# A change to a kernel

A Trainium2 kernel in Tile. Each change is traced through the code before it is run; then its result is given, and at the end why.

## The inputs

From the reference program:

~~~python
D_MODEL = 1024
BATCH = 1
SEQ = 256
DEPTH = 2
CHUNK = 64
Q_BLOCK = 128
N_MIXERS = 3
N_HEADS = 16
HEAD_DIM = D_MODEL // N_HEADS
INNER = N_HEADS * HEAD_DIM
IDX_HEADS = 8
IDX_DIM = 64
TOPK_MAX = 256
DIFF_HEADS = N_HEADS // 2
DIFF_DIM = HEAD_DIM
ROPE_THETA = 10000.0
LN_EPS = 1e-5
RMS_EPS = 1e-5
ALPHA = (2.0 * DEPTH) ** 0.25
BETA = (8.0 * DEPTH) ** -0.25
A_IN = 4 * INNER + IDX_HEADS * IDX_DIM + IDX_HEADS + IDX_DIM
B_IN = 4 * INNER
C_IN = 4 * INNER
N_MEM = 256
GRID_W = 64
EPS = 1e-6
FOURIER_GROUPS = 4
FOURIER_GROUP_DIM = D_MODEL // 8
FOURIER_WIDTH = FOURIER_GROUPS * FOURIER_GROUP_DIM
NA_HEADS = 4
NA_HEAD_DIM = D_MODEL // 8
NA_WIDTH = NA_HEADS * NA_HEAD_DIM
NA_KH = 8
NA_KW = 16
AB_IN_WIDTH = FOURIER_WIDTH + 3 * NA_WIDTH
AB_OUT_WIDTH = FOURIER_WIDTH + NA_WIDTH
CONV_WIDTH = 3
XA_HEADS = 4
XA_HEAD_DIM = D_MODEL // XA_HEADS
D_FF = 2 * D_MODEL
N_EVEN = (DEPTH + 1) // 2
N_ODD = DEPTH // 2
_drawn_inputs = setup_inputs
def setup_inputs(seed=0):
    out = dict(first_inputs(seed))
    for name, value in second_inputs(seed + 1).items():
        if name != "x":
            out[name + "_2"] = value
    return out
def setup_inputs(seed=0):
    import zlib
    import numpy as np
    out = dict(_drawn_inputs(seed))
    spreads = {}
    factors = {'rpb_2': 8.0, 'xa_norm_g_2': 3.354, 'ffn_conv_b_2': 3.534}
    for name, (base, spread) in spreads.items():
        noise = np.random.default_rng([zlib.crc32(name.encode()), seed]).standard_normal(out[name].shape)
        drawn = base * np.exp(spread * noise) if base else spread * noise
        out[name] = __import__('jax').numpy.asarray(drawn.astype(out[name].dtype))
    for name, factor in factors.items():
        out[name] = (out[name] * factor).astype(out[name].dtype)
    return out
~~~

## The kernel

This version passes the check below.

~~~python
from contextlib import ExitStack
import numpy as np
import concourse.bass as bass
import concourse.tile as tile
from concourse import mybir
from concourse._compat import with_exitstack
F32 = mybir.dt.float32
F32R = mybir.dt.float32r
AF = mybir.ActivationFunctionType
OP = mybir.AluOpType
AX = mybir.AxisListType
S = 256
D = 1024
KT = D // 128
HEADS = 16
ALPHA = 4.0 ** 0.25
NEG = -1e30
OUT_OF_REACH = -3.0e38
TAKEN = -3.3e38
COLS = {}
_n = 0
for _name, _w in (("mem", 8), ("mix0", 8), ("mix1", 8), ("xa0", 8), ("xa1", 8), ("ffn0", 8), ("ffn1", 8),
                  ("conv_c", 24), ("conv_w0", 48), ("conv_w1", 48), ("conv_b0", 16), ("conv_b1", 16)):
    COLS[_name] = (_n, _w)
    _n += _w
N_COLS = _n
CUTS = {"w_in_a": ((0, 3072, 512, 4), (3072, 4096, 256, 8), (4096, 4680, 584, 2)),
        "w_in_b": ((0, 2048, 256, 8), (2048, 3072, 512, 4), (3072, 4096, 256, 8)),
        "w_in_ab": ((0, 1536, 256, 8), (1536, 2048, 512, 4)),
        "w_in_c": ((0, 3072, 256, 8),)}
for _n in ("w_out_a", "w_out_b", "w_out_ab", "w_out_c", "xa_wo0", "xa_wo1"):
    CUTS[_n] = ((0, D, 512, 4),)
for _i in range(2):
    CUTS[f"xa_wq{_i}"] = ((0, D, 256, 8),)
    CUTS[f"xa_wkv{_i}"] = ((0, 2 * D, 256, 8),)
    CUTS[f"ffn_w_up{_i}"] = ((0, 4096, 256, 8),)
    CUTS[f"ffn_w_down{_i}"] = ((0, D, 512, 4),)
def pieces_of(name, rows):
    at, res = 0, {}
    for c0, c1, n, k in CUTS[name]:
        for c in range(c0, c1, n):
            for k0 in range(0, rows // 128, k):
                res[name, k0, k, c, c + n] = at
                at += 128 * k * n
    return res
@with_exitstack
def kernel_body(ctx: ExitStack, tc: tile.TileContext, I, out, dbg=None):
    nc = tc.nc
    V, A, T, G = nc.vector, nc.scalar, nc.tensor, nc.gpsimd
    const = ctx.enter_context(tc.tile_pool(name="const", bufs=1))
    hpool = ctx.enter_context(tc.tile_pool(name="hpool", bufs=1))
    big = ctx.enter_context(tc.tile_pool(name="big", bufs=11))
    wrp = ctx.enter_context(tc.tile_pool(name="wrp", bufs=3))
    whp = ctx.enter_context(tc.tile_pool(name="whp", bufs=6))
    wlp = ctx.enter_context(tc.tile_pool(name="wlp", bufs=6))
    sm = ctx.enter_context(tc.tile_pool(name="sm", bufs=3))
    tiny = ctx.enter_context(tc.tile_pool(name="tiny", bufs=6))
    psum = ctx.enter_context(tc.tile_pool(name="psum", bufs=1, space=bass.MemoryType.PSUM))
    ctx.enter_context(tc.manual_schedule(engines={mybir.EngineType.PE}))
    def b8(name, shape, dt=F32):
        return big.tile(shape, dt, tag="b8", name=name)
    def ps_proj(shape):
        return psum.tile(shape, F32, tag="pj", name="pj", bufs=4)
    def ps_logit(shape):
        return psum.tile(shape, F32, tag="lg", name="lg", bufs=2)
    def ps_trans(shape):
        return psum.tile(shape, F32, tag="tp", name="tp", bufs=1)
    def ps_out(shape):
        return psum.tile(shape, F32, tag="po", name="po", bufs=1)
    def s1(name, shape, dt=F32):
        return sm.tile(shape, dt, tag="s1", name=name, bufs=3)
    def s15(name, shape, dt=F32):
        return sm.tile(shape, dt, tag="s15", name=name, bufs=6)
    def s2(name, shape, dt=F32):
        return sm.tile(shape, dt, tag="s2", name=name, bufs=6)
    def s25(name, shape, dt=F32):
        return sm.tile(shape, dt, tag="s25", name=name, bufs=2)
    h = hpool.tile([128, 2, D], F32, name="h")
    xr = I["x"].rearrange("(t p) d -> p t d", p=128)
    def load_x(t):
        for c in range(2):
            nc.sync.dma_start(h[:, t, c * 512:c * 512 + 512], xr[:, t, c * 512:c * 512 + 512])
    load_x(0)
    ident = const.tile([128, 128], F32, name="ident")
    nc.scalar.dma_start(ident, I["ident"])
    rope = const.tile([128, 2, 2, 2, 32], F32, name="rope")
    nc.scalar.dma_start(rope, I["rope"].rearrange("(t p) a b c -> p t a b c", p=128))
    cols = const.tile([128, N_COLS], F32, name="cols")
    nc.scalar.dma_start(cols, I["cols"])
    bmask = const.tile([128, 128], F32, name="bmask")
    nc.scalar.dma_start(bmask, I["bmask"])
    half = const.tile([128, 1], F32, name="half")
    V.memset(half, -0.5)
    ones = const.tile([128, 256], F32, name="ones")
    V.memset(ones, 1.0)
    def col(name, i):
        o, w = COLS[name]
        return cols[:, o + i:o + i + 1]
    offsets = {}
    def wview(key):
        name, k0, k, c0, c1 = key
        if name not in offsets:
            offsets[name] = pieces_of(name, 2048 if "down" in name else D)
        n = k * (c1 - c0)
        at = offsets[name][key]
        return I[name][at:at + 128 * n].rearrange("(p k n) -> p k n", p=128, k=k)
    loaded = {}
    hold = []
    def load(key, parts=1):
        if key is None or key in loaded:
            return
        name, k0, k, c0, c1 = key
        n = c1 - c0
        raw = wrp.tile([128, k, n], F32, tag="wr", name="wr")
        for a in range(0, k, k // parts):
            nc.sync.dma_start(raw[:, a:a + k // parts], wview(key)[:, a:a + k // parts])
        step = k // 2
        hs, ls = [], []
        with ExitStack() as behind:
            for ins in hold:
                behind.enter_context(tc.issue_after(ins.ins))
            for a in range(0, k, step):
                hi = whp.tile([128, step, n], F32R, tag="wh", name="wh")
                lo = wlp.tile([128, step, n], F32R, tag="wl", name="wl")
                A.activation(hi, raw[:, a:a + step], AF.Copy)
                V.tensor_tensor(lo, raw[:, a:a + step], hi.bitcast(F32), OP.subtract)
                hs.append(hi)
                ls.append(lo)
        every = slice(None)
        loaded[key] = ((lambda i, cs=every: hs[i // step][:, i % step, cs]),
                       (lambda i, cs=every: ls[i // step][:, i % step, cs]))
    def weight(key):
        load(key)
        return loaded.pop(key)
    def split(hi, lo, src):
        a = A.activation(hi, src, AF.Copy)
        return a, V.tensor_tensor(lo, src, hi.bitcast(F32), OP.subtract)
    class Unit:
        def __init__(self, cost, go, key=None, label=None):
            self.cost, self.go, self.key, self.label = cost, go, key, label
    def ahead(units, i, then):
        for u in units[i + 1:]:
            if u.key is not None:
                return load(u.key)
        load(then)
    def first_key(units):
        return next((u.key for u in units if u.key is not None), None)
    def run(units, then=None):
        for i, u in enumerate(units):
            load(u.key)
            ahead(units, i, then)
            u.go()
    def weave(main, *lanes, pace=0, window=2, then=None):
        now, seen = 0.0, {}
        pos = [[0] * len(jobs) for jobs in lanes]
        ready = [[0.0] * len(jobs) for jobs in lanes]
        last0 = [-1e9] * len(lanes)
        def due(n, j):
            jobs, at = lanes[n], pos[n]
            i = at[j]
            if i == len(jobs[j]) or (j and at[j - 1] <= i and at[j - 1] < len(jobs[j - 1])):
                return None
            if i == 0 and j >= window and at[j - window] < 2 and len(jobs[j - window]) > 1:
                return None
            f, c, d, lab = jobs[j][i]
            if lab is not None and lab not in seen:
                return None
            r = ready[n][j] + d
            if lab is not None:
                r = max(r, seen[lab] + 1500)
            if i == 0:
                r = max(r, last0[n] + pace)
            return r
        def step(force=False):
            nonlocal now
            best = None
            for n, jobs in enumerate(lanes):
                for j in range(len(jobs)):
                    r = due(n, j)
                    if r is not None and (force or r <= now):
                        key = (r,) if force else (-pos[n][j], r)
                        if best is None or key < best[0]:
                            best = (key, n, j, r)
            if best is None:
                return False
            _, n, j, r = best
            f, c, d, lab = lanes[n][j][pos[n][j]]
            f()
            now = max(now, r)
            if pos[n][j] == 0:
                last0[n] = now
            now += c
            pos[n][j] += 1
            ready[n][j] = now
            return True
        for i, u in enumerate(main):
            load(u.key)
            ahead(main, i, then)
            u.go()
            now += u.cost
            if u.label is not None:
                seen[u.label] = now
            step()
        while step(True):
            pass
    def label(units, name):
        units[-1].label = name
        return units
    def product(o, a, b, first, last):
        T.matmul(o, a[0], b[0], start=first, stop=False)
        T.matmul(o, a[1], b[0], start=False, stop=False)
        T.matmul(o, a[0], b[1], start=False, stop=last)
    def proj_t(name, n0, xT, evac):
        xh, xl = xT
        st = {}
        key = (name, 0, KT, n0, n0 + 256)
        def begin():
            st["w"] = weight(key)
            st["ps"] = ps_proj([128, 2, 256])
        def part(f, ks, lo):
            fs = slice(f * 128, f * 128 + 128)
            (wh, wl), ps = st["w"], st["ps"]
            for k in ks:
                if lo:
                    T.matmul(ps[:, f], wl(k, fs), xh[:, k], start=False, stop=(k == KT - 1))
                else:
                    T.matmul(ps[:, f], wh(k, fs), xh[:, k], start=(k == 0), stop=False)
                    T.matmul(ps[:, f], wh(k, fs), xl[:, k], start=False, stop=False)
        def unit(i):
            f, j = divmod(i, 3)
            def go():
                if i == 0:
                    begin()
                part(f, range(KT) if j == 2 else range(4 * j, 4 * j + 4), j == 2)
                if i == 5:
                    evac(st["ps"])
            return go
        return [Unit(870, unit(i), key if i == 0 else None) for i in range(6)]
    def proj_x(name, pieces, xT, evac, kc=4):
        xh, xl = xT
        c0, c1 = pieces[0][0], pieces[-1][1]
        st = {}
        def unit(k0, t, pi, j):
            a, b = pieces[pi]
            cs = slice(a - c0, b - c0)
            ts = slice(t * 128, t * 128 + 128)
            begin = t == 0 and pi == 0 and j == 0
            key = (name, k0, kc, c0, c1)
            def go():
                if begin:
                    if k0 == 0:
                        st["b"] = [[ps_proj([128, d - c]) for (c, d) in pieces] for _ in range(2)]
                    st["w"] = weight(key)
                wh, wl = st["w"]
                o = st["b"][t][pi]
                hk = kc // 2
                for k in range(kc) if j == 2 else range(j * hk, j * hk + hk):
                    if j < 2:
                        T.matmul(o, xh[:, k0 + k, ts], wh(k, cs), start=(k0 + k == 0), stop=False)
                        T.matmul(o, xl[:, k0 + k, ts], wh(k, cs), start=False, stop=False)
                    else:
                        T.matmul(o, xh[:, k0 + k, ts], wl(k, cs), start=False, stop=(k0 + k == KT - 1))
                if k0 + kc == KT and pi == len(pieces) - 1 and j == 2:
                    evac(t, st["b"][t])
            return Unit(kc * (b - a) * 0.422, go, key if begin else None)
        return [unit(k0, t, pi, j) for k0 in range(0, KT, kc) for t in range(2) for pi in range(len(pieces)) for j in range(3)]
    def proj_out(wname, xT, groups):
        xh, xl = xT
        st = {"b": {}, "w": {}}
        res = []
        for gi, k0 in enumerate(groups):
            first, end = gi == 0, gi == len(groups) - 1
            order = [(t, c) for t in range(2) for c in range(2)] if end else [(t, c) for c in range(2) for t in range(2)]
            def unit(t, c, j, k0=k0, first=first, end=end):
                ts = slice(t * 128, t * 128 + 128)
                key = (wname, k0, 4, c * 512, c * 512 + 512) if t == 0 and j == 0 else None
                def go():
                    if key:
                        st["w"][c] = weight(key)
                    if first and j == 0:
                        st["b"][t, c] = ps_proj([128, 512])
                    wh, wl = st["w"][c]
                    o = st["b"][t, c]
                    for k in range(4) if j == 2 else range(2 * j, 2 * j + 2):
                        if j == 2:
                            T.matmul(o, xh(k0 + k, ts), wl(k), start=False, stop=(end and k == 3))
                        else:
                            T.matmul(o, xh(k0 + k, ts), wh(k), start=(first and k == 0), stop=False)
                            T.matmul(o, xl(k0 + k, ts), wh(k), start=False, stop=False)
                return Unit(860, go, key)
            res.append([unit(t, c, j) for t, c in order for j in range(3)])
        return res, st["b"]
    def power(var):
        r = tiny.tile([128, 1], F32, name="rstd")
        G.tensor_tensor(r, var, half, OP.pow)
        return r
    def sumsq(src, ssq, c):
        junk = s2("junk", [128, 512])
        return A.activation(junk, src[:, c * 512:c * 512 + 512], AF.Square, scale=1.0 / 32.0, accum_out=ssq[:, c:c + 1])
    def rms_r(ssq):
        v = tiny.tile([128, 1], F32, name="ms")
        V.tensor_scalar(v, ssq[:, 0:1], ssq[:, 1:2], 1e-6, op0=OP.add, op1=OP.add)
        return power(v)
    def trans_half(xT, s, t, q, gname):
        xh, xl = xT
        ts = slice(t * 128, t * 128 + 128)
        ps = ps_logit([128, 4, 128])
        for i in range(4):
            k = 4 * q + i
            T.transpose(ps[:, i], s[:, k * 128:k * 128 + 128], ident)
        if gname is None:
            ks = slice(4 * q, 4 * q + 4)
            ends = split(xh[:, ks, ts], xl[:, ks, ts], ps)
        else:
            for i in range(4):
                k = 4 * q + i
                a = A.activation(xh[:, k, ts], ps[:, i], AF.Copy, scale=col(gname, k))
                v = V.scalar_tensor_tensor(xl[:, k, ts], ps[:, i], col(gname, k), xh[:, k, ts].bitcast(F32),
                                           op0=OP.mult, op1=OP.subtract)
            ends = (a, v)
        return ends
    def new_xT():
        return b8("xh", [128, KT, 256], F32R), b8("xl", [128, KT, 256], F32R)
    def add_rms(bank, t, gname=None):
        ssq = tiny.tile([128, 2], F32, name="ssq")
        for c in range(2):
            cs = slice(c * 512, c * 512 + 512)
            V.tensor_tensor(h[:, t, cs], bank[t, c], h[:, t, cs], OP.add)
            q = sumsq(h[:, t], ssq, c)
        return rms_r(ssq), q
    def scaled(dst, src, r):
        for c in range(2):
            cs = slice(c * 512, c * 512 + 512)
            i = V.tensor_scalar(dst[:, cs], src[:, cs], r, None, op0=OP.mult)
        return i
    def add_ln(bank, t, layer, gb):
        st = tiny.tile([128, 2, 6], F32, name="bnst")
        for c in range(2):
            cs = slice(c * 512, c * 512 + 512)
            V.scalar_tensor_tensor(h[:, t, cs], h[:, t, cs], ALPHA, bank[t, c], op0=OP.mult, op1=OP.add)
            V.bn_stats(st[:, c], h[:, t, cs])
        mv = tiny.tile([128, 2], F32, name="mv")
        V.bn_aggr(mv, st)
        ve = tiny.tile([128, 1], F32, name="ms")
        V.tensor_scalar(ve, mv[:, 1:2], 1e-5, None, op0=OP.add)
        r = power(ve)
        for c in range(2):
            cs = slice(c * 512, c * 512 + 512)
            V.scalar_tensor_tensor(h[:, t, cs], h[:, t, cs], mv[:, 0:1], gb[:, 0, cs], op0=OP.subtract, op1=OP.mult)
            i = V.scalar_tensor_tensor(h[:, t, cs], h[:, t, cs], r, gb[:, 1, cs], op0=OP.mult, op1=OP.add)
        return i
    def ln_params(layer):
        gb = b8("lngb", [128, 2, D])
        for i, nm in enumerate(("ln_g", "ln_b")):
            src = I[nm]
            nc.scalar.dma_start(gb[:, i], bass.AP(tensor=src.tensor, offset=src.offset + layer * D, ap=[[0, 128], [1, D]]))
        return gb
    def boundary(last, bank, gname, fill, then, ln=None):
        xT = new_xT()
        gb = ln_params(ln) if ln is not None else None
        xn = b8("xn", [128, 2, D]) if gname is not None else None
        src = {}
        nxt, then = then, first_key(fill) or then
        def norm(t):
            if ln is not None:
                i = add_ln(bank, t, ln, gb)
                if gname is None:
                    src[t] = h[:, t]
                    return [i]
                ssq = tiny.tile([128, 2], F32, name="ssq")
                for c in range(2):
                    q = sumsq(h[:, t], ssq, c)
                r = rms_r(ssq)
            else:
                r, q = add_rms(bank, t)
            src[t] = xn[:, t]
            return [scaled(xn[:, t], h[:, t], r), q]
        def transposes(t):
            for q in range(2):
                ends = trans_half(xT, src[t], t, q, gname)
            return ends
        run(last[:6], then)
        hold[:] = norm(0)
        if ln is None:
            run(last[6:10])
            transposes(0)
            run(last[10:])
            hold[:] = norm(1)
            cut = min(5, len(fill))
            run(fill[:cut], first_key(fill[cut:]) or nxt)
        else:
            run(last[6:])
            hold[:] = norm(1)
            first, cut = len(fill) // 3, (5 * len(fill)) // 6
            run(fill[:first], first_key(fill[first:]) or nxt)
            transposes(0)
            run(fill[first:cut], first_key(fill[cut:]) or nxt)
        ends = transposes(1)
        run(fill[cut:], nxt)
        hold[:] = ends
        return xT
    def dump(n):
        if dbg is not None and dbg == n:
            nc.sync.dma_start(out.rearrange("(t p) d -> p t d", p=128), h)
            return True
        return False
    KV = {}
    def memory():
        mem = b8("mem", [128, 2, D])
        nc.sync.dma_start(mem, I["mem"].rearrange("(t p) d -> p t d", p=128))
        xT = KV["m"] = (b8("mh", [128, KT, 256], F32R), b8("ml", [128, KT, 256], F32R))
        steps = []
        for t in range(2):
            ssq = tiny.tile([128, 2], F32, name="ssq")
            for c in range(2):
                sumsq(mem[:, t], ssq, c)
            s = mem[:, t]
            scaled(s, s, rms_r(ssq))
            for q in range(2):
                steps.append((lambda s=s, t=t, q=q: trans_half(xT, s, t, q, "mem"), 450, 20000 if not steps else 4000, None))
        return steps
    def kv_units(layer):
        w = f"xa_wkv{layer}"
        def lazily(us, parts, shape, dt):
            f = us[0].go
            def first():
                for nm in parts:
                    KV[layer, nm] = b8(nm, shape, dt)
                f()
            us[0].go = first
            return us
        us = []
        for i in range(4):
            def evac(ps, i=i):
                split(KV[layer, "kh"][:, 2 * i:2 * i + 2], KV[layer, "kl"][:, 2 * i:2 * i + 2], ps)
            us.append(proj_t(w, i * 256, KV["m"], evac))
        vs = []
        for i in range(4):
            def evac(t, bk, i=i):
                A.activation(KV[layer, "v"][:, t, i * 256:i * 256 + 256], bk[0], AF.Copy)
            vs.append(proj_x(w, [(D + i * 256, D + i * 256 + 256)], KV["m"], evac, kc=KT))
        lazily(us[0], ("kh", "kl"), [128, KT, 256], F32R)
        lazily(vs[0], ("v",), [128, 2, D], F32)
        return vs[:2] + us + vs[2:] if layer else vs + us
    filler = []
    def fill(n):
        return sum((filler.pop(0) for _ in range(min(n, len(filler)))), [])
    def rotate(dst, ps, t, nh):
        v = ps.rearrange("p (h a d) -> p h a d", a=2, d=32)
        tmp = s2("ropet", [128, nh, 2, 32])
        c = rope[:, t, 0][:, None].to_broadcast([128, nh, 2, 32])
        s = rope[:, t, 1][:, None].to_broadcast([128, nh, 2, 32])
        d = dst.rearrange("p (h a d) -> p h a d", a=2, d=32)
        V.tensor_tensor(d, v, c, OP.mult)
        V.tensor_tensor(tmp, v[:, :, ::-1], s, OP.mult)
        V.tensor_tensor(d, d, tmp, OP.add)
    def heads_T(dstT, f0, src, t, nf, bank=ps_trans):
        ps = bank([128, nf, 128])
        for i in range(nf):
            T.transpose(ps[:, i], src[:, i * 128:i * 128 + 128], ident)
        A.activation(dstT[:, f0:f0 + nf, t * 128:t * 128 + 128], ps, AF.Copy)
    SEGS = ((0, 0, 128), (1, 128, 256))
    def head_steps(weights_of, qT, kT, v, sg, gate, oh, ol):
        st = {}
        def logits(hd):
            pb, f = (hd % 2) * 64, hd // 2
            ps = ps_logit([128, 384])
            T.matmul(ps[:, 0:128], qT[pb:pb + 64, f, 0:128], kT[pb:pb + 64, f, 0:128], start=True, stop=True)
            T.matmul(ps[:, 128:384], qT[pb:pb + 64, f, 128:256], kT[pb:pb + 64, f, 0:256], start=True, stop=True)
            st["P", hd] = weights_of(ps)
        def trans(hd):
            P = st.pop(("P", hd))
            pt_ps = ps_trans([128, 384])
            for i in range(3):
                T.transpose(pt_ps[:, i * 128:i * 128 + 128], P[:, i * 128:i * 128 + 128], ident)
            pt = st["pt", hd] = s15("pt", [128, 384])
            A.activation(pt, pt_ps, AF.Copy)
        def values(hd):
            pt = st.pop(("pt", hd))
            if hd % 2 == 0:
                st["po"] = ps_out([128, 256])
            po = st["po"]
            pb, f = (hd % 2) * 64, hd // 2
            hs = slice(hd * 64, hd * 64 + 64)
            T.matmul(po[pb:pb + 64, 0:256], v[:, 0, hs], pt[:, 0:256], start=True, stop=False)
            T.matmul(po[pb:pb + 64, 128:256], v[:, 1, hs], pt[:, 256:384], start=False, stop=True)
            if hd % 2 == 1:
                og = s1("og", [128, 256])
                if gate == 1.0:
                    V.tensor_tensor(og, po, sg[:, f], OP.mult)
                else:
                    V.scalar_tensor_tensor(og, po, gate, sg[:, f], op0=OP.mult, op1=OP.mult)
                split(oh[:, f], ol[:, f], og)
        return logits, trans, values
    def chains(steps, heads, after, after_v, costs, wait):
        logits, trans, values = steps
        return [[(lambda i=i: logits(i), costs[0], 0, after(i)), (lambda i=i: trans(i), costs[1], wait, None),
                 (lambda i=i: values(i), costs[2], 2500, after_v(i))] for i in range(heads)]
    def layer_a(xT):
        w = "w_in_a"
        qiT = b8("qiT", [128, 4, 256])
        kiT = s1("kiT", [128, 256])
        wi = const.tile([128, 2, 8], F32, name="wi")
        irots = {}
        def idx_evac(t, bk):
            raw = s25("iraw", [128, 584])
            A.activation(raw[:, :292], bk[0], AF.Copy)
            A.activation(raw[:, 292:], bk[1], AF.Copy)
            V.tensor_scalar(wi[:, t], raw[:, 512:520], 8.0 ** -0.5, None, op0=OP.mult)
            rot = irots[t] = s25("irot", [128, 640])
            rotate(rot[:, :512], raw[:, :512], t, 8)
            rotate(rot[:, 512:576], raw[:, 520:584], t, 1)
            V.tensor_copy(rot[:, 576:640], rot[:, 512:576])
        def idx_T(t):
            heads_T(qiT, 0, irots[t][:, :512], t, 4)
            heads_T(kiT[:, None], 0, irots[t][:, 512:640], t, 1, ps_logit)
        mask = const.tile([128, 384], F32, name="amask")
        acc = mask
        def score(hd):
            pb, f = (hd % 2) * 64, hd // 2
            ps = ps_logit([128, 384])
            for t, o, n in SEGS:
                T.matmul(ps[:, o:o + n], qiT[pb:pb + 64, f, t * 128:t * 128 + 128], kiT[pb:pb + 64, 0:n], start=True, stop=True)
            rel = s15("lgs", [128, 384])
            A.activation(rel, ps, AF.Relu, scale=0.125)
            for t, o, n in SEGS:
                if hd == 0:
                    V.tensor_scalar(acc[:, o:o + n], rel[:, o:o + n], wi[:, t, 0:1], None, op0=OP.mult)
                else:
                    V.scalar_tensor_tensor(acc[:, o:o + n], rel[:, o:o + n], wi[:, t, hd:hd + 1], acc[:, o:o + n],
                                           op0=OP.mult, op1=OP.add)
            if hd == 7:
                V.memset(acc[0:64, 64:128], OUT_OF_REACH)
                V.memset(acc[0:64, 128 + 192:128 + 256], OUT_OF_REACH)
                for r in range(8):
                    for t, o, n in SEGS:
                        m8 = tiny.tile([128, 8], F32, name="m8")
                        V.max(m8, acc[:, o:o + n])
                        V.match_replace(acc[:, o:o + n], m8, acc[:, o:o + n], TAKEN)
                V.tensor_scalar(mask, acc, TAKEN, NEG, op0=OP.is_gt, op1=OP.mult)
        qT = b8("qT", [128, KT, 256])
        kT = b8("kT", [128, KT, 256])
        v = b8("v", [128, 2, D])
        sg = b8("sg", [128, KT, 256])
        oh = b8("oh", [128, KT, 256], F32R)
        ol = b8("ol", [128, KT, 256], F32R)
        rots = {}
        def qk_half(nm, base, c):
            def evac(t, bk):
                rot = rots[nm, c, t] = s2("rot", [128, 512])
                rotate(rot, bk[0], t, 8)
            return proj_x(w, [(base + c * 512, base + c * 512 + 512)], xT, evac)
        def qk_T(nm, c, units):
            dst = qT if nm == "q" else kT
            tr = [Unit(440, lambda t=t: heads_T(dst, 4 * c, rots.pop((nm, c, t)), t, 4)) for t in range(2)]
            return units[:6] + [tr[0]] + units[6:8] + label([tr[1]], (nm, c)) + units[8:]
        def v_half(c):
            def evac(t, bk):
                A.activation(v[:, t, c * 512:c * 512 + 512], bk[0], AF.Copy)
            return proj_x(w, [(2048 + c * 512, 2048 + c * 512 + 512)], xT, evac)
        def g_piece(i):
            def evac(ps):
                e = s2("sige", [128, 2, 256])
                A.activation(e, ps, AF.Tanh, scale=0.5)
                V.scalar_tensor_tensor(sg[:, 2 * i:2 * i + 2], e, 1.0, ps, op0=OP.add, op1=OP.mult)
            return label(proj_t(w, 3072 + i * 256, xT, evac), ("g", i))
        def weights_of(ps):
            lg = s15("lgs", [128, 384])
            mx = tiny.tile([128, 2], F32, name="mx")
            for t, o, n in SEGS:
                V.tensor_tensor_reduce(out=lg[:, o:o + n], in0=ps[:, o:o + n], in1=mask[:, o:o + n], scale=1.0,
                                       scalar=-3e38, op0=OP.add, op1=OP.max, accum_out=mx[:, t:t + 1])
            nm = tiny.tile([128, 2], F32, name="nm")
            V.tensor_scalar(nm, mx, -0.125, None, op0=OP.mult)
            P = s15("P", [128, 384])
            sums = tiny.tile([128, 2], F32, name="sums")
            for t, o, n in SEGS:
                A.activation(P[:, o:o + n], lg[:, o:o + n], AF.Exp, bias=nm[:, t:t + 1], scale=0.125,
                             accum_out=sums[:, t:t + 1])
            rec = tiny.tile([128, 2], F32, name="rec")
            V.reciprocal(rec, sums)
            for t, o, n in SEGS:
                V.tensor_scalar(P[:, o:o + n], P[:, o:o + n], rec[:, t:t + 1], None, op0=OP.mult)
            return P
        early = g_piece(0) + g_piece(1) + v_half(0) + qk_half("k", 1024, 0) + qk_T("k", 0, qk_half("q", 0, 0))
        idx = proj_x(w, [(4096, 4388), (4388, 4680)], xT, idx_evac, kc=2)
        for t in range(2):
            for q in range(2):
                trans_half(xT, h[:, t], t, q, None)
            run(idx[6 * t:6 * t + 6], first_key(idx[12:]))
        run(idx[12:], first_key(early))
        jobs = [[(lambda t=t: idx_T(t), 550, 8500 + 1000 * t, None)] for t in range(2)] + [[(lambda i=i: score(i), 650, 1500 if i == 0 else 0, None)] for i in range(8)]
        weave(early, jobs, then=(w, 0, 4, 1536, 2048))
        groups, bank = proj_out("w_out_a", (lambda k, ts: oh[:, k, ts], lambda k, ts: ol[:, k, ts]), (0, 4))
        jobs = chains(head_steps(weights_of, qT, kT, v, sg, 0.5, oh, ol), HEADS,
                      lambda i: ("q", i // 8), lambda i: ("g", i // 4) if i >= 8 else None, (650, 330, 350), 6500)
        main = (qk_T("q", 0, qk_half("k", 1024, 1)) + qk_T("k", 1, qk_half("q", 0, 1)) + qk_T("q", 1, v_half(1))
                + g_piece(2) + g_piece(3))
        mem = memory()
        filler.extend(kv_units(0))
        main += fill(2) + groups[0]
        weave(main, jobs, [mem], pace=3700, window=3, then=first_key(groups[1]))
        return groups[1], bank
    def layer_b(xT):
        w = "w_in_b"
        qT = b8("qT", [128, KT, 256])
        kT = b8("kT", [128, KT, 256])
        v = b8("v", [128, 2, D])
        sg = b8("sg", [128, KT, 256])
        oh = b8("oh", [128, KT, 256], F32R)
        ol = b8("ol", [128, KT, 256], F32R)
        def qk_piece(nm, i):
            dst, base = (qT, 0) if nm == "q" else (kT, 1024)
            def evac(ps):
                A.activation(dst[:, 2 * i:2 * i + 2], ps, AF.Copy)
            return label(proj_t(w, base + i * 256, xT, evac), (nm, i))
        def v_half(c):
            def evac(t, bk):
                A.activation(v[:, t, c * 512:c * 512 + 512], bk[0], AF.Copy)
            return proj_x(w, [(2048 + c * 512, 2048 + c * 512 + 512)], xT, evac)
        def g_piece(i):
            def evac(ps):
                e = s2("sige", [128, 2, 256])
                A.activation(e, ps, AF.Sigmoid)
                V.tensor_tensor(sg[:, 2 * i:2 * i + 2], ps, e, OP.mult)
            return label(proj_t(w, 3072 + i * 256, xT, evac), ("g", i))
        def weights_of(ps):
            for o in (0, 256):
                V.tensor_tensor(ps[:, o:o + 128], ps[:, o:o + 128], bmask, OP.add)
            beta = s15("P", [128, 384])
            u = s15("lgs", [128, 384])
            A.activation(u, ps, AF.Sigmoid, scale=-0.125)
            A.activation(beta, ps, AF.Sigmoid, scale=0.125)
            for t, o, n in SEGS:
                r = u[:, o:o + n][:, ::-1]
                V.tensor_tensor_scan(r, r, ones[:, :n], 1.0, OP.mult, OP.mult)
            for t, o, n in SEGS:
                V.tensor_tensor(beta[:, o:o + n - 1], beta[:, o:o + n - 1], u[:, o + 1:o + n], OP.mult)
            return beta
        groups, bank = proj_out("w_out_b", (lambda k, ts: oh[:, k, ts], lambda k, ts: ol[:, k, ts]), (0, 4))
        jobs = chains(head_steps(weights_of, qT, kT, v, sg, 1.0, oh, ol), HEADS,
                      lambda i: ("q", i // 4), lambda i: ("g", i // 4), (650, 330, 350), 6500)
        main = qk_piece("k", 0) + qk_piece("q", 0) + v_half(0)
        main += qk_piece("k", 1) + qk_piece("q", 1) + g_piece(0) + g_piece(1)
        main += qk_piece("k", 2) + qk_piece("q", 2) + qk_piece("k", 3) + qk_piece("q", 3)
        main += v_half(1) + g_piece(2) + g_piece(3) + groups[0]
        weave(main, jobs, pace=3700, window=3, then=first_key(groups[1]))
        return groups[1], bank
    def softmax(ps, scale, bias=None):
        mx = tiny.tile([128, 2], F32, name="mx")
        if bias is not None:
            lg = s2("lg2", [128, 2, 256])
            V.scalar_tensor_tensor(lg, ps, scale, bias, op0=OP.mult, op1=OP.add)
            scale = 1.0
        else:
            lg = ps
        V.tensor_reduce(mx, lg, AX.X, OP.max)
        nm = tiny.tile([128, 2], F32, name="nm")
        V.tensor_scalar(nm, mx, -scale, None, op0=OP.mult)
        P = s2("P2", [128, 2, 256])
        sums = tiny.tile([128, 2], F32, name="sums")
        for t in range(2):
            A.activation(P[:, t], lg[:, t], AF.Exp, bias=nm[:, t:t + 1], scale=scale, accum_out=sums[:, t:t + 1])
        rec = tiny.tile([128, 2], F32, name="rec")
        V.reciprocal(rec, sums)
        for t in range(2):
            V.tensor_scalar(P[:, t], P[:, t], rec[:, t:t + 1], None, op0=OP.mult)
        return P
    def trans_P(P):
        pt_ps = ps_trans([128, 2, 256])
        for t in range(2):
            for k in range(2):
                T.transpose(pt_ps[:, k, t * 128:t * 128 + 128], P[:, t, k * 128:k * 128 + 128], ident)
        return pt_ps
    def mix0(xT):
        w = "w_in_ab"
        dft_s = s25("dft_s", [128, 2, 2, 129])
        nc.scalar.dma_start(dft_s, I["dft_s"].rearrange("a (t p) s -> p a t s", p=128))
        dft_d = s1("dft_d", [128, 2, 128])
        nc.scalar.dma_start(dft_d, I["dft_d"].rearrange("a p d -> p a d"))
        oh = b8("oh", [128, KT, 256], F32R)
        ol = b8("ol", [128, KT, 256], F32R)
        qk = b8("naqk", [128, 8, 256])
        zv = b8("zv", [128, 8, 256])
        zf = zv[:, 0:4]
        v = zv[:, 4:8].rearrange("p (t a) b -> p t (a b)", t=2)
        st = {}
        biases = {}
        def load_bias(hd):
            biases[hd] = s2("nab", [128, 2, 256])
            nc.sync.dma_start(biases[hd], I["na_bias"][hd].rearrange("(t p) k -> p t k", p=128))
        load_bias(0)
        load_bias(1)
        def qk_piece(i):
            def evac(ps):
                A.activation(qk[:, 2 * i:2 * i + 2], ps, AF.Copy)
            return label(proj_t(w, 512 + i * 256, xT, evac), ("qk", i))
        def z_piece(i):
            def evac(ps):
                A.activation(zf[:, 2 * i:2 * i + 2], ps, AF.Copy)
            return label(proj_t(w, i * 256, xT, evac), ("z", i))
        def v_all():
            def evac(t, bk):
                A.activation(v[:, t], bk[0], AF.Copy)
            return label(proj_x(w, [(1536, 2048)], xT, evac), "v")
        def logits(hd):
            ps = ps_logit([128, 2, 256])
            for t in range(2):
                T.matmul(ps[:, t], qk[:, hd, t * 128:t * 128 + 128], qk[:, 4 + hd], start=True, stop=True)
            st["P", hd] = softmax(ps, 128.0 ** -0.5, biases.pop(hd))
            if hd < 2:
                load_bias(hd + 2)
        def trans(hd):
            pt = st["pt", hd] = s2("pt2", [128, 2, 256])
            A.activation(pt, trans_P(st.pop(("P", hd))), AF.Copy)
        def values(hd):
            pt = st.pop(("pt", hd))
            po = ps_out([128, 256])
            for k in range(2):
                T.matmul(po, v[:, k, hd * 128:hd * 128 + 128], pt[:, k], start=(k == 0), stop=(k == 1))
            og = s1("og", [128, 256])
            V.tensor_copy(og, po)
            split(oh[:, 4 + hd], ol[:, 4 + hd], og)
        def four1(g):
            z = st["z", g] = s2("zcs", [128, 2, 256])
            ps = ps_logit([128, 2, 256])
            for t in range(2):
                T.matmul(ps[:, t], zf[:, g, t * 128:t * 128 + 128], dft_d.rearrange("p a d -> p (a d)"), start=True, stop=True)
            A.activation(z, ps, AF.Copy)
        def four2(g):
            z = st.pop(("z", g))
            po = ps_out([128, 2, 256])
            for a in range(2):
                for t in range(2):
                    T.matmul(po[:, a, 0:129], z[:, t, a * 128:a * 128 + 128], dft_s[:, a, t], start=(t == 0), stop=(t == 1))
            og = s1("og", [128, 256])
            scale = float((256.0 * 128.0) ** -0.5)
            odd = s1("odd", [128, 127])
            V.tensor_scalar(odd, po[:, 1, 1:128], scale, None, op0=OP.mult)
            V.scalar_tensor_tensor(og[:, 1:128], po[:, 0, 1:128], scale, odd, op0=OP.mult, op1=OP.add)
            V.scalar_tensor_tensor(og[:, 129:256][:, ::-1], po[:, 0, 1:128], scale, odd, op0=OP.mult, op1=OP.subtract)
            V.tensor_scalar(og[:, 0:129:128], po[:, 0, 0:129:128], scale, None, op0=OP.mult)
            split(oh[:, g], ol[:, g], og)
        groups, bank = proj_out("w_out_ab", (lambda k, ts: oh[:, k, ts], lambda k, ts: ol[:, k, ts]), (4, 0))
        jobs = chains((logits, trans, values), 4, lambda i: ("qk", 2 + i // 2), lambda i: "v", (860, 440, 860), 5500)
        fourier = [[(lambda g=g: four1(g), 860, 0, ("z", 1)), (lambda g=g: four2(g), 870, 1500, None)] for g in range(4)]
        main = qk_piece(0) + qk_piece(2) + v_all() + qk_piece(1) + qk_piece(3) + z_piece(0) + z_piece(1) + groups[0]
        weave(main, jobs, fourier, then=first_key(groups[1]))
        return groups[1], bank
    def conv3(dst, src, w0, w1, w2, b=None):
        if b is None:
            V.tensor_scalar(dst, src, w1, None, op0=OP.mult)
        else:
            V.tensor_scalar(dst, src, w1, b, op0=OP.mult, op1=OP.add)
        V.scalar_tensor_tensor(dst[:, 1:256], src[:, 0:255], w0, dst[:, 1:256], op0=OP.mult, op1=OP.add)
        V.scalar_tensor_tensor(dst[:, 0:255], src[:, 1:256], w2, dst[:, 0:255], op0=OP.mult, op1=OP.add)
    def mix1(xT):
        w = "w_in_c"
        oh = b8("oh", [128, KT, 256], F32R)
        ol = b8("ol", [128, KT, 256], F32R)
        cs, ys = {}, {}
        units = []
        def piece(i):
            def gate_c(ps):
                cs[i] = s2("gc", [128, 2, 256])
                A.activation(cs[i], ps, AF.Copy)
            def conv(ps):
                c = cs.pop(i)
                y = ys[i] = s2("cy", [128, 2, 256])
                V.tensor_tensor(c, ps, c, OP.mult)
                for j in range(2):
                    f = 2 * i + j
                    conv3(y[:, j], c[:, j], col("conv_c", f), col("conv_c", 8 + f), col("conv_c", 16 + f))
            def gate_b(ps):
                y = ys.pop(i)
                V.tensor_tensor(y, ps, y, OP.mult)
                split(oh[:, 2 * i:2 * i + 2], ol[:, 2 * i:2 * i + 2], y)
            return proj_t(w, 1024 + i * 256, xT, gate_c) + proj_t(w, 2048 + i * 256, xT, conv) + proj_t(w, i * 256, xT, gate_b)
        for i in range(4):
            units += piece(i)
        groups, bank = proj_out("w_out_c", (lambda k, ts: oh[:, k, ts], lambda k, ts: ol[:, k, ts]), (0, 4))
        run(units + groups[0], first_key(groups[1]))
        return groups[1], bank
    def cross(layer, xT):
        w = f"xa_wq{layer}"
        kh, kl, v = KV[layer, "kh"], KV[layer, "kl"], KV[layer, "v"]
        vh = b8("vh", [128, 2, D], F32R)
        vl = b8("vl", [128, 2, D], F32R)
        oh = b8("oh", [128, KT, 256], F32R)
        ol = b8("ol", [128, KT, 256], F32R)
        st = {}
        def q_piece(hd):
            def evac(ps):
                st["q", hd] = (s2("qh", [128, 2, 256], F32R), s2("ql", [128, 2, 256], F32R))
                ends = split(*st["q", hd], ps)
                cs = slice(hd * 256, hd * 256 + 256)
                with tc.issue_after(ends[0].ins), tc.issue_after(ends[1].ins):
                    split(vh[:, :, cs], vl[:, :, cs], v[:, :, cs])
            return label(proj_t(w, hd * 256, xT, evac), hd)
        def logits(hd):
            ps = ps_logit([128, 2, 256])
            qh, ql = st.pop(("q", hd))
            for t in range(2):
                ts = slice(t * 128, t * 128 + 128)
                for k in range(2):
                    product(ps[:, t], (qh[:, k, ts], ql[:, k, ts]), (kh[:, 2 * hd + k], kl[:, 2 * hd + k]), k == 0, k == 1)
            st["P", hd] = softmax(ps, 1.0 / 16.0)
        def trans(hd):
            pt = st["pt", hd] = (s2("pth", [128, 2, 256], F32R), s2("ptl", [128, 2, 256], F32R))
            split(*pt, trans_P(st.pop(("P", hd))))
        def values(hd):
            ph, pl = st.pop(("pt", hd))
            po = ps_out([128, 2, 256])
            for j in range(2):
                fs = slice(hd * 256 + j * 128, hd * 256 + j * 128 + 128)
                for k in range(2):
                    product(po[:, j], (vh[:, k, fs], vl[:, k, fs]), (ph[:, k], pl[:, k]), k == 0, k == 1)
            og = s2("og2", [128, 2, 256])
            V.tensor_copy(og, po)
            split(oh[:, 2 * hd:2 * hd + 2], ol[:, 2 * hd:2 * hd + 2], og)
        groups, bank = proj_out(f"xa_wo{layer}", (lambda k, ts: oh[:, k, ts], lambda k, ts: ol[:, k, ts]), (0, 4))
        jobs = chains((logits, trans, values), 4, lambda i: i, lambda i: None, (1300, 440, 1300), 5000)
        weave(q_piece(0) + q_piece(1) + q_piece(2) + q_piece(3) + groups[0], jobs, then=first_key(groups[1]))
        return groups[1], bank
    def ffn(layer, xT):
        w = f"ffn_w_up{layer}"
        hid = [[b8("hh", [128, KT, 256], F32R), b8("hl", [128, KT, 256], F32R)] for _ in range(2)]
        ys = {}
        units = []
        def piece(i):
            def conv(ps):
                y = ys[i] = s2("cy", [128, 2, 256])
                for j in range(2):
                    f = 2 * i + j
                    conv3(y[:, j], ps[:, j], col(f"conv_w{layer}", f), col(f"conv_w{layer}", 16 + f),
                          col(f"conv_w{layer}", 32 + f), col(f"conv_b{layer}", f))
                A.activation(y, y, AF.Gelu)
            def gate(ps):
                y = ys.pop(i)
                V.tensor_tensor(y, ps, y, OP.mult)
                hh, hl = hid[i // 4]
                s = slice(2 * i % 8, 2 * i % 8 + 2)
                split(hh[:, s], hl[:, s], y)
            return proj_t(w, 2048 + i * 256, xT, conv) + proj_t(w, i * 256, xT, gate)
        for i in range(8):
            units += piece(i)
        groups, bank = proj_out(f"ffn_w_down{layer}",
                                (lambda k, ts: hid[k // 8][0][:, k % 8, ts], lambda k, ts: hid[k // 8][1][:, k % 8, ts]),
                                (0, 4, 8, 12))
        for g in groups[:-1]:
            units += g
        run(units, first_key(groups[-1]))
        return groups[-1], bank
    def final(last, bank):
        fg = b8("fg", [128, D])
        src = I["final_g"]
        nc.scalar.dma_start(fg, bass.AP(tensor=src.tensor, offset=src.offset, ap=[[0, 128], [1, D]]))
        o = out.rearrange("(t p) d -> p t d", p=128)
        ys = b8("ys", [128, 2, D])
        for t in range(2):
            run(last[6 * t:6 * t + 6])
            r, _ = add_rms(bank, t)
            for c in range(2):
                cs = slice(c * 512, c * 512 + 512)
                V.tensor_tensor(ys[:, t, cs], h[:, t, cs], fg[:, cs], OP.mult)
            V.tensor_scalar(ys[:, t, :512], ys[:, t, :512], r, None, op0=OP.mult)
            nc.sync.dma_start(o[:, t, :512], ys[:, t, :512])
            A.activation(ys[:, t, 512:], ys[:, t, 512:], AF.Copy, scale=r)
            nc.scalar.dma_start(o[:, t, 512:], ys[:, t, 512:])
    xT = new_xT()
    load(("w_in_a", 0, 2, 4096, 4680), 2)
    load_x(1)
    last, bank = layer_a(xT)
    xT = boundary(last, bank, None, fill(2), ("w_in_b", 0, KT, 1024, 1280), ln=0)
    if dump(1):
        return
    last, bank = layer_b(xT)
    xT = boundary(last, bank, "mix0", fill(3), ("w_in_ab", 0, KT, 512, 768), ln=1)
    if dump(2):
        return
    last, bank = mix0(xT)
    filler.extend(kv_units(1))
    xT = boundary(last, bank, "xa0", fill(2), ("xa_wq0", 0, KT, 0, 256))
    if dump(3):
        return
    last, bank = cross(0, xT)
    xT = boundary(last, bank, "ffn0", fill(2), ("ffn_w_up0", 0, KT, 2048, 2304))
    if dump(4):
        return
    last, bank = ffn(0, xT)
    xT = boundary(last, bank, "mix1", fill(2), ("w_in_c", 0, KT, 1024, 1280))
    if dump(5):
        return
    last, bank = mix1(xT)
    xT = boundary(last, bank, "xa1", fill(8), ("xa_wq1", 0, KT, 0, 256))
    if dump(6):
        return
    last, bank = cross(1, xT)
    xT = boundary(last, bank, "ffn1", [], ("ffn_w_up1", 0, KT, 2048, 2304))
    if dump(7):
        return
    last, bank = ffn(1, xT)
    final(last, bank)
def _constants():
    f = np.float32
    inv = (f(1.0) / (f(10000.0) ** (np.arange(0, 64, 2, dtype=f) / f(64)))).astype(f)
    ang = np.arange(S, dtype=f)[:, None] * inv[None, :]
    c, s = np.cos(ang), np.sin(ang)
    rope = np.stack([np.stack([c, c], 1), np.stack([-s, s], 1)], 1).astype(f)
    ns, nd = np.arange(S), np.arange(128)
    ps = 2.0 * np.pi * ((ns[:, None] * ns[None, :]) % S) / S
    pd = 2.0 * np.pi * ((nd[:, None] * nd[None, :]) % 128) / 128
    dft_s = np.stack([np.cos(ps), np.sin(ps)])[:, :, :129].astype(f)
    dft_d = np.stack([np.cos(pd), -np.sin(pd)]).astype(f)
    q = np.arange(128)
    bmask = np.where(q[None, :] < q[:, None], f(0), f(NEG)).astype(f)
    i, cq = np.arange(S)[:, None] // 64, np.arange(S)[:, None] % 64
    r, ck = np.arange(S)[None, :] // 64, np.arange(S)[None, :] % 64
    start = np.clip(cq - 8, 0, 48)
    inside = (ck >= start) & (ck < start + 16)
    place = np.where(inside, (r - i + 7) * 32 + (ck - cq + 15), 31)
    return {"ident": np.eye(128, dtype=f), "rope": rope, "dft_s": dft_s, "dft_d": dft_d, "bmask": bmask}, place
def _arrays(inputs):
    a = {k: np.asarray(v) for k, v in inputs.items()}
    consts, place = _constants()
    per = lambda v: v.reshape(-1, 128).T
    parts = [a["mem_norm_g_2"], a["mix_norm_g_2"][0], a["mix_norm_g_2"][1], a["xa_norm_g_2"][0], a["xa_norm_g_2"][1],
             a["ffn_norm_g_2"][0], a["ffn_norm_g_2"][1], a["conv_c_2"][0], a["ffn_conv_w_2"][0], a["ffn_conv_w_2"][1],
             a["ffn_conv_b_2"][0], a["ffn_conv_b_2"][1]]
    d = {
        "x": a["x"][0], "mem": a["mem_2"][0],
        "w_in_a": a["w_in_a"][0], "w_out_a": a["w_out_a"][0], "w_in_b": a["w_in_b"][0], "w_out_b": a["w_out_b"][0],
        "ln_g": a["ln_g"], "ln_b": a["ln_b"],
        "w_in_ab": a["w_in_ab_2"][0], "w_out_ab": a["w_out_ab_2"][0], "w_in_c": a["w_in_c_2"][0], "w_out_c": a["w_out_c_2"][0],
        "final_g": a["final_norm_g_2"],
        "cols": np.concatenate([per(p) for p in parts], axis=1),
        "na_bias": np.pad(a["rpb_2"][0], ((0, 0), (0, 0), (0, 1)), constant_values=NEG).reshape(4, -1)[:, place],
    }
    for i in range(2):
        for n in ("xa_wq", "xa_wkv", "xa_wo", "ffn_w_up", "ffn_w_down"):
            d[f"{n}{i}"] = a[f"{n}_2"][i]
    d.update(consts)
    for name in CUTS:
        w = d[name]
        d[name] = np.concatenate([w[k0 * 128:(k0 + k) * 128, c0:c1].reshape(k, 128, c1 - c0).transpose(1, 0, 2).ravel()
                                  for _, k0, k, c0, c1 in pieces_of(name, w.shape[0])])
    return {k: np.ascontiguousarray(v) for k, v in d.items()}
def kernel(**inputs):
    import concourse.bacc as _bacc
    from concourse.bass_utils import run_bass_kernel_spmd as _run
    nc = _bacc.Bacc("TRN2", target_bir_lowering=False, num_devices=1)
    arrays = {f"in_{k}_dram": v for k, v in _arrays(inputs).items()}
    ins = {k[3:-5]: nc.dram_tensor(k, v.shape, mybir.dt.from_np(v.dtype), kind="ExternalInput").ap()
           for k, v in arrays.items()}
    out = nc.dram_tensor("out_0_dram", (S, D), F32, kind="ExternalOutput").ap()
    with tile.TileContext(nc) as tc:
        kernel_body(tc, ins, out)
    r = _run(nc, [arrays], core_ids=[0])
    return r.results[0]["out_0_dram"].reshape(1, S, D)
~~~

## The check

Each version is built for the chip and then run in the instruction-level simulator with its race detector on. The run must end, and the outputs must be finite and agree with the reference within bounds. A version can fail by a data race, a semaphore race, a deadlock, NaN or inf, wrong values, a read of memory that it has not written, or a refusal by the build. The simulator fills memory that was never written with NaN and refuses most reads of bytes that still belong to an earlier tile. Tile gives a tile its slot at its first write; tiles of one tag take their slots in the order in which the code first writes them, while other ready work may be reordered; a deadlock over slots is found when the kernel is built. The race detector takes semaphore waits and drains, with what follows from them, as order. Queue order serves between TensorE's matmuls and transposes, except in the row-tile case below; on another engine it does not order a compute instruction's write after an earlier compute instruction's read, whatever the distance. It also counts as data races, when nothing orders them, two engines on one PSUM bank and 32-partition quadrant, reads included; two matmuls from different row tiles of one tiling mode into one bank and quadrant; and two Pool instructions in which different Q7 cores both read or both write the same 16 partitions, the cores being counted from each operand's start partition. A wait on an engine's compute instruction covers its earlier compute instructions. Most reads of SBUF or PSUM bytes last written under another tensor's name are refused, padding included.

## Change 1, to the kernel above

~~~diff
--- before.py
+++ after.py
@@ -815,9 +815,7 @@
                 fs = slice(hd * 256 + j * 128, hd * 256 + j * 128 + 128)
                 for k in range(2):
                     product(po[:, j], (vh[:, k, fs], vl[:, k, fs]), (ph[:, k], pl[:, k]), k == 0, k == 1)
-            og = s2("og2", [128, 2, 256])
-            V.tensor_copy(og, po)
-            split(oh[:, 2 * hd:2 * hd + 2], ol[:, 2 * hd:2 * hd + 2], og)
+            split(oh[:, 2 * hd:2 * hd + 2], ol[:, 2 * hd:2 * hd + 2], po)
         groups, bank = proj_out(f"xa_wo{layer}", (lambda k, ts: oh[:, k, ts], lambda k, ts: ol[:, k, ts]), (0, 4))
         jobs = chains((logits, trans, values), 4, lambda i: i, lambda i: None, (1300, 440, 1300), 5000)
         weave(q_piece(0) + q_piece(1) + q_piece(2) + q_piece(3) + groups[0], jobs, then=first_key(groups[1]))
~~~

### Trace

1. The diff has one hunk, in `values(hd)` of `cross`. It removes `og = s2("og2", [128, 2, 256])` and `V.tensor_copy(og, po)`, and passes `po` instead of `og` to `split(oh[:, 2 * hd:2 * hd + 2], ol[:, 2 * hd:2 * hd + 2], ...)`. Touched: tag "s2" of pool `sm` (6 slots), the PSUM tag "po" (1 bank), and slices of `oh` and `ol`.

2. Operand legality. `split` issues `A.activation(hi, src, AF.Copy)` and `V.tensor_tensor(lo, src, hi.bitcast(F32), OP.subtract)`. With `src = po`, ScalarE reads fp32 PSUM and writes SBUF; VectorE reads one PSUM input and one SBUF input. The Trainium skill's PSUM page allows a VectorE instruction at most one tensor input from PSUM, and `hi` is in SBUF, so the limit is kept. The same form runs in `kv_units`, where `split(KV[layer, "kh"]..., ps)` takes a projection bank, and in `trans`, with `trans_P(...)`.

3. Shapes. `po` is [128, 2, 256] fp32, 2048 bytes per partition, exactly one bank. `oh[:, 2*hd:2*hd+2]` is [128, 2, 256]; for hd = 0 it is rows 0 and 1, for hd = 1 rows 2 and 3, for hd = 3 rows 6 and 7 of KT = 8. The shapes agree, and `lo` has the same shape.

4. Do ScalarE and VectorE now collide on the bank of `po`? The activation reads `po` and writes `hi`; the subtract reads `po` and `hi`. The subtract has a read-after-write on `hi`, so it waits for the activation's completion. The two reads of the bank are therefore ordered by a semaphore wait that Tile derives from `hi`. Both use all 128 partitions, and the `hi` region is identical in both instructions.

5. Does the next writer of the "po" bank wait for both readers? The tag has `bufs=1`. For hd = 1, `po = ps_out([128, 2, 256])` is first written by the first matmul of `product(po[:, 0], ...)`. The release of the hd = 0 tile depends on all accessors: the matmuls, the activation and the subtract. The last of these is the subtract, which itself follows the activation. Formerly the only reader was `V.tensor_copy`; now there are two, both recorded through the tile's access history. The matmul for hd = 1 waits on them.

6. Could the single "po" bank deadlock now that it is held longer? The readers wait for the matmuls of the same `values` and for slots of `oh` and `ol`. Those are `b8` tiles, named at the head of `cross`, first written at hd = 0 exactly as before by `split`. Their first write moves from being behind a copy to directly behind the matmuls. The order of "b8" first writes is `vh`, `vl` from `q_piece(0)`'s evac, then `oh`, `ol`: unchanged, since the logits of head 0 carry label 0 and come after that evac.

7. Do `oh` and `ol` wait for something that needs the "po" bank? "b8" has 11 slots. At `cross(0)`, live tiles include the memory pair `mh`, `ml` while filler remains, `xh`, `xl`, `kh`, `kl`, `v`, then `vh`, `vl`, `oh`, `ol`: 2 + 2 + 3 + 4 = 11. The mix0 tiles `oh`, `ol`, `qk`, `zv` and `xn` have their last readers in earlier PE work. None of those slot owners needs a later `values`, and `oh` fits without waiting on `po`. In `cross(1)` the fillers are used up (`fill(8)`), so `mh`, `ml` are past their last reader.

8. The "s2" tag loses one allocation per head. The six slots then rotate over `qh`, `ql`, `P2`, `pth`, `ptl` and the neighbours `junk`. Removing `og2`, which is written after `pth`/`ptl` and read by `split`, only removes a demand. Could the altered rotation create a cycle? Each tile's writer follows its own inputs, and its readers come later in PE order. For head 3, `qh`/`ql` of the pieces are written at evac and freed by `logits`; the write order contains no tile whose release needs a later member, because the removed one was released by ACT and DVE alone, and fewer first writes mean each later tile displaces a tile written earlier in the sequence than with the extra one present?

9. That last clause is corrected: slots come from a free pool, so no later tile displaces a member at a fixed distance; with `og2` gone there is one holder fewer. The readers of the others were issued no later than before. Demand falls.

10. Waits that leave with the copy: the wait of `tensor_copy` on the matmuls passes to the activation, and `split` reading `og` is gone. Values: `hi` is the rounded `po`, and `lo` is `po - hi`, equal bit for bit to the copied result, since fp32 `tensor_copy` keeps fp32.

11. PSUM accumulation: `po[:, 0]` closes with `stop=(k == 1)` and `po[:, 1]` likewise before either read; `start` for j = 1 comes after j = 0 has finished, so clearing bits harms no sum.

12. Riskiest access: the two engines reading one bank, closed by `hi.bitcast(F32)` as the subtract's input. The forecast is a pass.

Verdict before the run: it passes the check (chance of passing: 95 in 100).

### Result

The version deadlocked.

~~~text
DeadlockException: Deadlock detected!
Tile ol_4856 (needed by I-5103, InstTensorTensor from kernel.py::137) is waiting for a slot of tag 'b8' of pool 'big' (bufs=11); all of that tag's slots are held by kh_3637, kl_3638, mh_815, ml_816, oh_4855, v_1570, v_4800, vh_4853, vl_4854, xh_4580, xl_4581.
Tile po_5203 (needed by I-5204, InstMatmult from kernel.py::210) is waiting for a slot of tag 'po' (without tag= or offset=, a tile's tag is its name) of pool 'psum' (bufs=1); all of that tag's slots are held by po_5089.
Tile wr_5508 (needed by I-5509, InstDMACopy from kernel.py::116) is waiting for a slot of tag 'wr' (without tag= or offset=, a tile's tag is its name) of pool 'wrp' (bufs=3); all of that tag's slots are held by wr_5325, wr_5388, wr_5410.
Tile wh_5331 (needed by I-5333, InstActivation from kernel.py::125) is waiting for a slot of tag 'wh' (without tag= or offset=, a tile's tag is its name) of pool 'whp' (bufs=6); all of that tag's slots are held by wh_5018, wh_5128, wh_5132, wh_5242, wh_5246, wh_5327.
Tile wl_5328 (needed by I-5330, InstTensorTensor from kernel.py::126) is waiting for a slot of tag 'wl' (without tag= or offset=, a tile's tag is its name) of pool 'wlp' (bufs=6); all of that tag's slots are held by wl_5015, wl_5019, wl_5129, wl_5133, wl_5243, wl_5247.
If the tiles on a line above must be live at the same time, raise bufs= for their tag or give some of them another tag.
  line 954, in kernel: with tile.TileContext(nc) as tc:
~~~

## Trying a fix

Step 7 counts 11 "b8" tiles in `cross(0)` but misses a second `v`. After `mix0`, `filler` begins with the last `xa_wkv0` piece and the first V piece of `kv_units(1)`. `fill(2)` at "xa0" runs both, so v_4800 joins v_1570: `mh`, `ml`, two `v`, `kh`, `kl`, `xh`, `xl`, `vh`, `vl`, `oh` are 11, and ol_4856 is the twelfth. Head 3's query piece must release `xh`, `xl` or v_1570. The copy used to free the "po" bank meanwhile; now the subtract holds po_5089 until `ol` has a slot, while po_5203's matmul stands ahead of that piece in PE order. The later weight lines follow. A repair that keeps the direct split can give `ol` a slot without later PE work. A twelfth 8 KiB buffer would strain SBUF; running one filler piece at "xa0" postpones `v` and keeps the direct split.

~~~diff
--- before.py
+++ after.py
@@ -879,5 +879,5 @@
     last, bank = mix0(xT)
     filler.extend(kv_units(1))
-    xT = boundary(last, bank, "xa0", fill(2), ("xa_wq0", 0, KT, 0, 256))
+    xT = boundary(last, bank, "xa0", fill(1), ("xa_wq0", 0, KT, 0, 256))
     if dump(3):
         return
~~~

`cross(0)` then needs exactly 11 "b8" tiles, so `ol` gets its slot at head 0 and "po" is freed by ScalarE and VectorE alone. The V pieces move to "ffn0", the first two K pieces to "mix1", and `fill(8)` takes the last four before `cross(1)`. There `mh`, `ml`, `v`, `kh`, `kl`, `xh`, `xl`, `xn` make 8 beside tiles already released. The risk is the shifted weight prefetch and the zero margin at 11. Chance of passing: 90 in 100.

The patched version passed the check.

The pass confirms that freeing one "b8" slot lets the direct split stand; no chip ran it. The patch removes the slot deadlock and gives up one of the two filler lists beside the "xa0" norm. The text before the patch places po_5203's matmul ahead of head 3's query piece. With the costs in `weave`, it stands inside that piece, after its fourth unit and ahead of its last two, and those two are still needed to release `xh`, `xl` or v_1570. The forecast's "The V pieces move" is wrong: only the first moves, the second already ran at "ffn0". Likewise, of the two K pieces, only the first moves to "mix1". The margin in `cross(0)` is now zero.

## Why change 1 failed

The deciding rule comes from the code and the message: a tile holds its slot until the last of its accessors, writers and readers, has run, and `manual_schedule(engines={mybir.EngineType.PE})` keeps TensorE in the order of the code. Before the change the subtract could wait for `ol` while holding only `og`, one of six "s2" slots, so `V.tensor_copy(og, po)` kept that wait off the single bank.

On a chip. The build stops while the instructions are being ordered, so no program exists and nothing reaches a chip.

The trace in hindsight. Step 7 went wrong: its sum lists one `v`, although seven of layer 0's eight filler lists are spent by `fill(2)`, `fill(2)` and `fill(3)`, so the next `fill(2)` must reach into `kv_units(1)`, where `lazily` makes another.

Its sentence "None of those slot owners needs a later `values`" asked about the wrong order. What mattered was whether an owner's release comes after the next `values`; running `weave` with costs 870, 1300, 440 and 1300 would have shown it.

Step 6 asked the right question, then closed it because the order of "b8" first writes was unchanged, which says nothing about whether a slot is free. Step 5 saw that the bank's release follows the subtract but did not join this to the subtract's wait for `ol`. Step 10 listed the waits that left, yet not the one that moved onto the bank. Step 12 therefore named the wrong risk.

To carry over. When a copy out of a PSUM tile is removed, check whether any new reader must first obtain a slot for its output, and whether that slot's release lies later in the fixed TensorE order than the next write that needs the PSUM tile's slot. Count the live tiles with those made early by filler work.
